# A change to a kernel

A Trainium2 kernel in raw Bass. Each change is traced through the code before it is run; then its result is given, and at the end why.

## The inputs

From the reference program:

~~~python
D_MODEL = 1024
BATCH = 1
SEQ = 512
DEPTH = 1
HEAD_DIM = 64
LRU_WIDTH = D_MODEL // 2
LRU_BLOCKS = 8
LRU_BLOCK_DIM = LRU_WIDTH // LRU_BLOCKS
CONV_WIDTH = 4
LRU_C = 8.0
NSA_HEADS = D_MODEL // 128
NSA_KV_HEADS = 2
NSA_GROUP = NSA_HEADS // NSA_KV_HEADS
NSA_WIDTH = NSA_HEADS * HEAD_DIM
NSA_KV_WIDTH = NSA_KV_HEADS * HEAD_DIM
CMP_LEN = 32
CMP_STRIDE = 16
SLC_LEN = 64
N_SELECT = 16
WINDOW = 512
SLC_Q_CHUNK = 32
FOX_HEADS = D_MODEL // 128
FOX_WIDTH = FOX_HEADS * HEAD_DIM
Q_BLOCK = 128
D_MIX = LRU_WIDTH + NSA_WIDTH + FOX_WIDTH
IN_SPLITS = (LRU_WIDTH, LRU_WIDTH,
             NSA_WIDTH, NSA_KV_WIDTH, NSA_KV_WIDTH, NSA_KV_WIDTH, NSA_KV_WIDTH, NSA_KV_WIDTH, NSA_KV_WIDTH,
             3 * NSA_HEADS, NSA_WIDTH,
             FOX_WIDTH, FOX_WIDTH, FOX_WIDTH, FOX_HEADS, FOX_WIDTH)
D_IN = sum(IN_SPLITS)
IN_OFFSETS = tuple(int(o) for o in np.cumsum(IN_SPLITS)[:-1])
NORM_EPS = 1e-6
NEG_INF = -1e30
FORCE_SCORE = 1e9
def setup_inputs(seed: int = 0) -> dict:
    key = jax.random.key(seed)
    ks = jax.random.split(key, 22)
    f32 = jnp.float32
    def nrm(k, shape, scale):
        return jax.random.normal(k, shape, f32) * scale
    L = DEPTH
    a0 = jax.random.uniform(ks[10], (L, LRU_WIDTH), f32, 0.9, 0.999)
    return {
        'x': nrm(ks[0], (BATCH, SEQ, D_MODEL), 1.0),
        'norm_g': 1.0 + nrm(ks[1], (L, D_MODEL), 0.1),
        'w_in': nrm(ks[2], (L, D_MODEL, D_IN), D_MODEL ** -0.5),
        'w_out': nrm(ks[3], (L, D_MIX, D_MODEL), D_MIX ** -0.5),
        'conv_w': nrm(ks[4], (L, CONV_WIDTH, LRU_WIDTH), CONV_WIDTH ** -0.5),
        'conv_b': nrm(ks[5], (L, LRU_WIDTH), 0.02),
        'lru_wa': nrm(ks[6], (L, LRU_BLOCKS, LRU_BLOCK_DIM, LRU_BLOCK_DIM), LRU_BLOCK_DIM ** -0.5),
        'lru_ba': nrm(ks[7], (L, LRU_WIDTH), 0.1),
        'lru_wx': nrm(ks[8], (L, LRU_BLOCKS, LRU_BLOCK_DIM, LRU_BLOCK_DIM), LRU_BLOCK_DIM ** -0.5),
        'lru_bx': nrm(ks[9], (L, LRU_WIDTH), 0.1),
        'lru_lambda': jnp.log(a0) - jnp.log1p(-a0),
        'nsa_q_g': 1.0 + nrm(ks[11], (L, HEAD_DIM), 0.1),
        'nsa_k_g': 1.0 + nrm(ks[12], (L, 3, HEAD_DIM), 0.1),
        'cmp_pe_k': nrm(ks[13], (L, CMP_LEN, HEAD_DIM), 0.1),
        'cmp_pe_v': nrm(ks[14], (L, CMP_LEN, HEAD_DIM), 0.1),
        'cmp_wk': nrm(ks[15], (L, CMP_LEN, HEAD_DIM, HEAD_DIM), (CMP_LEN * HEAD_DIM) ** -0.5),
        'cmp_wv': nrm(ks[16], (L, CMP_LEN, HEAD_DIM, HEAD_DIM), (CMP_LEN * HEAD_DIM) ** -0.5),
        'nsa_gate_b': nrm(ks[17], (L, 3 * NSA_HEADS), 0.1),
        'fox_q_g': 1.0 + nrm(ks[18], (L, HEAD_DIM), 0.1),
        'fox_k_g': 1.0 + nrm(ks[19], (L, HEAD_DIM), 0.1),
        'fox_f_b': 2.0 + nrm(ks[20], (L, FOX_HEADS), 0.5),
    }
def setup_inputs(seed=0):
    import zlib
    import numpy as np
    out = dict(_drawn_inputs(seed))
    spreads = {}
    factors = {'conv_b': 3.551,
     'lru_ba': 8.0,
     'lru_bx': 8.0,
     'nsa_q_g': 8.0,
     'nsa_k_g': 8.0,
     'cmp_pe_k': 8.0,
     'cmp_pe_v': 3.499,
     'nsa_gate_b': 8.0,
     'fox_q_g': 5.491,
     'fox_k_g': 5.369}
    for name, (base, spread) in spreads.items():
        noise = np.random.default_rng([zlib.crc32(name.encode()), seed]).standard_normal(out[name].shape)
        drawn = base * np.exp(spread * noise) if base else spread * noise
        out[name] = jnp.asarray(drawn.astype(out[name].dtype))
    for name, factor in factors.items():
        out[name] = (out[name] * factor).astype(out[name].dtype)
    return out
~~~

## The kernel

This version passes the check below. Parts that the changes do not touch are left out, as marked.

~~~python
from contextlib import ExitStack
import numpy as np
import concourse.bass as bass
from concourse import mybir
F32 = mybir.dt.float32
F32R = mybir.dt.float32r
BF16 = mybir.dt.bfloat16
ACT = mybir.ActivationFunctionType
ALU = mybir.AluOpType
AX = mybir.AxisListType
P = 128
SEQ, D = 512, 1024
HD = 64
KT = D // P
NT = SEQ // P
LRU_T = 512 // P
HEADS = 8
KVH = 2
GROUP = HEADS // KVH
CMP_LEN, CMP_STRIDE = 32, 16
N_CMP = (SEQ - CMP_LEN) // CMP_STRIDE + 1
CMP_PAD = 32
CONV = 4
D_MIX = 1536
ET = D_MIX // P
EPS = 1e-6
NEG = -1e30
CHUNKS = ([("u", j) for j in range(4)] + [("fg", 0), ("kc", 0), ("vc", 0), ("ks", 0), ("kw", 0)]
# ... lines 29 to 31 left out
N_IN = len(CHUNKS)
N_STREAM = N_IN + ET
AT = {x: c for c, x in enumerate(CHUNKS)}
NORMED = [c for c, (kind, _) in enumerate(CHUNKS) if kind in ("ks", "kw", "nq", "fq", "fk")]
TOKEN_MAJOR = ("vn", "vf")
NSA_END = AT["zl", 3] + 1
FOX_END = AT["zn", 3] + 1
RAW, HL = 3, 4
AHEAD = 3
T_LAG, V_LAG = 3, 5
S_RING, P_RING, PT_RING, M_RING = 4, 4, 3, 8
EARLY, MIDDLE = 1, 3
COLS = {"u": 0, "zl": 512, "nq": 1024, "kc": 1536, "vc": 1664, "ks": 1792, "vs": 1920, "kw": 2048, "vw": 2176,
        "gl": 2304, "zn": 2328, "fq": 2840, "fk": 3352, "vf": 3864, "fl": 4376, "zf": 4384}
CH = {}
_at = 0
for _n, _w in (("norm_g", KT), ("conv_w", CONV * LRU_T), ("conv_b", LRU_T), ("ba", LRU_T), ("bx", LRU_T),
               ("lam", LRU_T), ("nq_g", 1), ("kcmp_g", 1), ("ks_g", 1), ("kw_g", 1), ("fq_g", 1), ("fk_g", 1),
               ("fg_b", 1), ("pe_k", CMP_LEN // 2), ("pe_v", CMP_LEN // 2)):
    CH[_n] = _at
    _at += _w
CH_W = _at
IDENT, BLOCK, CAUSAL, CMPMASK, CONST_W = 0, P, 2 * P, 3 * P, 3 * P + NT * CMP_PAD
FIRST_Z = AT["zn", 0]
TAIL_AT = (AT["ks", 0], AT["ks", 0], AT["kw", 0], AT["nq", 0], AT["nq", 2], AT["vn", 0], AT["vn", 1], AT["vn", 1])
OUT_ORDER = (2, 0, 3, 1)
POOL_SQUARES = (1, 3)
VECTOR_SQUARES = tuple(k for k in range(KT) if k not in POOL_SQUARES)
GAIN = {"ks": "ks_g", "kw": "kw_g", "nq": "nq_g", "fq": "fq_g", "fk": "fk_g"}
def program(nc, xT, x_tok, w_in, w_out, chan, const, lru_w, cmp_w, out):
    ctx = ExitStack()
    with ctx:
        def sem(name):
            return ctx.enter_context(nc.semaphore(name))
        def sb(name, shape, dt=F32, where=ctx):
            return where.enter_context(nc.sbuf_tensor(name, shape, dt))
        raw = sb("raw", [P, RAW, D])
# ... lines 69 to 82 left out
        qr = sb("qr", [P, 2, SEQ])
# ... lines 84 to 140 left out
        bank = [ctx.enter_context(nc.psum_tensor(f"bank{i}", [P, SEQ], F32)) for i in range(8)]
        PROJ = (bank[6], bank[0], bank[1])
        AUX_A, AUX_B, MEAN = bank[2], bank[3], bank[4]
        NORM_W = bank[5]
        SCORE = (bank[4], bank[5], bank[6], bank[0])
        PT = (bank[7], bank[1])
        PTB = len(PT)
        OUT = (bank[2], bank[3])
# ... lines 149 to 151 left out
        raw_loaded = [sem(f"raw_loaded{i}") for i in range(RAW)]
        wh_ready, wl_ready, w_used = sem("wh_ready"), sem("wl_ready"), sem("w_used")
        xh_ready, xl_ready, x_sq = sem("xh_ready"), sem("xl_ready"), sem("x_sq")
        x_sq_pool, x_sq_used = sem("x_sq_pool"), sem("x_sq_used")
# ... lines 156 to 161 left out
        lam_act, csp_ready = sem("lam_act"), sem("csp_ready")
        zl_sig, zl_done, sel_ready = sem("zl_sig"), sem("zl_done"), sem("sel_ready")
        ones_ready = sem("ones_ready")
        lru_sqrt, lru_seed = sem("lru_sqrt"), sem("lru_seed")
        lru_ix, lru_ixs, lru_h = sem("lru_ix"), sem("lru_ixs"), sem("lru_h")
        fg_act, gates_T, gates_ready, c_ready = sem("fg_act"), sem("gates_T"), sem("gates_ready"), sem("c_ready")
        kv_shifted = [sem("kv_shifted_k"), sem("kv_shifted_v")]
        kv_pe_ready, cmp_prod = sem("kv_pe_ready"), sem("cmp_prod")
        cmp_evac, cmp_sq, cmp_mean, cmp_std = sem("cmp_evac"), sem("cmp_sq"), sem("cmp_mean"), sem("cmp_std")
        k_cmp_n, k_cmp_hr, k_cmp_ready = sem("k_cmp_n"), sem("k_cmp_hr"), sem("k_cmp_ready")
        v_cmp_T, v_cmp_ready = sem("v_cmp_T"), sem("v_cmp_ready")
        sq_ready, norm_mean, norm_seed = sem("sq_ready"), sem("norm_mean"), sem("norm_seed")
        normed, h_ready, l_ready, stacked = sem("normed"), sem("h_ready"), sem("l_ready"), sem("stacked")
        cmp_s, cmp_shift, cmp_exp, cmp_p = sem("cmp_s"), sem("cmp_shift"), sem("cmp_exp"), sem("cmp_p")
        cmp_pT, cmp_pT_sb, cmp_o, cmp_o_read = sem("cmp_pT"), sem("cmp_pT_sb"), sem("cmp_o"), sem("cmp_o_read")
        s_ready, max_ready, p_ready = sem("s_ready"), sem("max_ready"), sem("p_ready")
        pT_ready, pT_dve, pT_act = sem("pT_ready"), sem("pT_dve"), sem("pT_act")
        av_done, head_done = sem("av_done"), sem("head_done")
        oT_ready, z_sig, y_ready = sem("oT_ready"), sem("z_sig"), sem("y_ready")
        yh_ready, yl_ready = sem("yh_ready"), sem("yl_ready")
        out_sum, out_ready, res_loaded, stored = sem("out_sum"), sem("out_ready"), sem("res_loaded"), sem("stored")
        def chain(eng, name):
            s, n = sem(name), [0]
            def link(ins):
                n[0] += 1
                ins.then_inc(s, 1)
                eng().wait_ge(s, n[0])
            return link
        def proj_units(c):
            return sum(1 if k not in TOKEN_MAJOR else NT if j % 2 == 0 else 0 for k, j in CHUNKS[:c])
        def proj_bank(unit):
            first = max(proj_units(c) for c in (0, NSA_END, FOX_END) if proj_units(c) <= unit)
            return PROJ[(unit - first) % len(PROJ)]
        def wait_bank(eng, unit):
            if unit >= len(PROJ):
                eng.wait_ge(proj_read, unit - len(PROJ) + 1)
        def nth_normed(c):
            return NORMED.index(c)
        def stack_copies(c):
            return sum(0 if CHUNKS[x][0] in ("nq", "fq") else 4 for x in NORMED[:c])
        def pool_square(k):
            return (sq, work)[POOL_SQUARES.index(k)][:, :]
        def half_of(s):
            return slice(s * HD, (s + 1) * HD)
        def key_planes(c, s):
            kind, j = CHUNKS[c]
            if kind == "fk":
                return kh_fox[:, 2 * j + s, :], kl_fox[:, 2 * j + s, :]
            k = s + (KVH if kind == "kw" else 0)
            return kh_nsa[:, k, :], kl_nsa[:, k, :]
        def operand_parts(c, s):
            kind, j = CHUNKS[c]
            own, other = half_of(s), half_of(1 - s)
            if kind in ("nq", "fq"):
                q = (q_nsa if kind == "nq" else q_fox)[:, 2 * j + s, :]
                return q[own, :], q[other, :]
            return tuple(plane[own, :] for plane in key_planes(c, s))
        def wait_slot(eng, c):
            k = c - HL
            if k >= N_IN:
                eng.wait_ge(w_used, k - N_IN + 1)
            elif k >= 0:
                eng.wait_ge(proj_done, proj_units(k + 1))
        heads = [("nsa", h, b) for h in range(HEADS) for b in (1, 2)] + [("fox", h, 0) for h in range(HEADS)]
        NSA_UNITS, UNITS = 2 * HEADS * NT, len(heads) * NT
        def scores_of(u):
            group, h, b = heads[u // NT]
            if group == "nsa":
                k = 2 * (b - 1) + h // GROUP
                return q_nsa[:, h, :], kh_nsa[:, k, :], kl_nsa[:, k, :]
            return q_fox[:, h, :], kh_fox[:, h, :], kl_fox[:, h, :]
        def values_of(u):
            group, h, b = heads[u // NT]
            if group == "nsa":
                k = 2 * (b - 1) + h // GROUP
                return v_nsa[:, :, k * HD:(k + 1) * HD]
            return v_fox[:, :, h * HD:(h + 1) * HD]
        def by_token(ap):
            return ap.rearrange("p (t q) -> p t q", t=NT)
        def wait_pT(eng, u):
            if u % NT == NT - 1:
                eng.wait_ge(pT_act, u // NT + 1)
            else:
                eng.wait_ge(pT_dve, 3 * (u // NT) + u % NT + 1)
        def steps(first, last):
            return [(s, (lambda u: u if first <= u < last else None)) for s in range(first, last + V_LAG + 2)]
        block = ctx.enter_context(nc.Block())
        @block.sync
        def _(sp):
            def load_w(c):
                if c >= N_STREAM:
                    return
                if c >= RAW:
                    sp.wait_ge(wl_ready, c - RAW + 1)
                src = w_in[c] if c < N_IN else w_out[c - N_IN]
                sp.dma_start(raw[:, c % RAW, :], src).then_inc(raw_loaded[c % RAW], 16)
            def stack(c):
                n = nth_normed(c)
                sp.wait_ge(h_ready, 2 * n + 2)
                sp.wait_ge(l_ready, n + 1)
                for s in range(2):
                    own, other = half_of(s), half_of(1 - s)
                    for plane in key_planes(c, s):
                        sp.dma_start(plane[other, :].bitcast(F32), plane[own, :].bitcast(F32)).then_inc(stacked, 16)
            def pair_up(i):
                sp.wait_ge(proj_read, proj_units(AT["kc" if i == 0 else "vc", 0]) + 1)
                if i == 1:
                    sp.wait_ge(kv_pe_ready, 1)
                for g in range(KVH):
                    half = slice(g * HD, (g + 1) * HD)
                    sp.dma_start(kv_pair[0:HD, g, :], kv_cm[half, i, :]).then_inc(kv_shifted[i], 16)
                    sp.dma_start(kv_pair[HD:P, g, 0:SEQ - 1], kv_cm[half, i, 1:SEQ]).then_inc(kv_shifted[i], 16)
            sp.dma_start(chn[:, :], chan).then_inc(chan_loaded, 16)
            for k in range(KT):
                sp.dma_start(x_raw[:, k, :], xT[:, k, :]).then_inc(x_loaded[k], 16)
                if k == KT // 2 - 1:
                    load_w(0)
            load_w(1)
            load_w(2)
            sp.dma_start(cst[:, :], const).then_inc(const_loaded, 16)
            sp.dma_start(cmp_w_sb[:, :, :, :], cmp_w).then_inc(cmp_w_loaded, 16)
            load_w(3)
            sp.wait_ge(xl_ready, KT)
            sp.wait_ge(x_sq, len(VECTOR_SQUARES))
            sp.wait_ge(x_sq_pool, len(POOL_SQUARES))
            sp.dma_start(lru_w_sb[:, :, :, :], lru_w).then_inc(lru_w_loaded, 16)
            for c in range(4, N_STREAM + 6):
                load_w(c)
# ... lines 290 to 295 left out
                if c == N_IN + 4:
                    sp.wait_ge(proj_done, proj_units(N_IN))
                    sp.dma_start(x_res[:, :, :], x_tok).then_inc(res_loaded, 16)
            for n, t in enumerate(OUT_ORDER):
                sp.wait_ge(out_ready, 2 * (n + 1))
                sp.dma_start(out[t * P:(t + 1) * P, :], y_out[:, t, :]).then_inc(stored, 16)
            sp.wait_ge(stored, 16 * NT)
        @block.gpsimd
        def _(pool):
            nc.gpsimd.memset(ones[:, :], 1.0).then_inc(ones_ready, 1)
            nc.gpsimd.memset(eps1[:, :], EPS)
            nc.gpsimd.memset(half_eps[:, 0:1], -0.5 * EPS)
            nc.gpsimd.memset(half_eps[:, 1:2], -32 * EPS)
            nc.gpsimd.memset(eps64[:, :], 64 * EPS)
            nc.gpsimd.memset(one1[:, :], 1.0)
            nc.gpsimd.memset(c_parts[:, :], 0.0)
            nc.gpsimd.memset(k_cmp[:, :, :], 0.0)
            nc.gpsimd.memset(v_cmp[:, :, :], 0.0)
            nc.gpsimd.memset(v_blocks[:, :, :], 0.0).then_inc(small_consts, 1)
            for k in POOL_SQUARES:
                pool.wait_ge(x_loaded[k], 16)
                nc.gpsimd.tensor_tensor(pool_square(k), x_raw[:, k, :], x_raw[:, k, :], ALU.mult).then_inc(x_sq_pool, 1)
            for c in range(N_STREAM):
                pool.wait_ge(wh_ready, c + 1)
                nc.gpsimd.tensor_tensor(wl[:, c % HL, :], raw[:, c % RAW, :], wh[:, c % HL, :].bitcast(F32),
                                        ALU.subtract).then_inc(wl_ready, 1)
                j = c - AHEAD - 1
                if 0 <= j < LRU_T:
                    pool.wait_ge(lru_sig, 2 * j + 2)
                    nc.gpsimd.tensor_tensor(ig[:, j, :], ig[:, j, :], xc[:, j, :], ALU.mult).then_inc(lru_ix, 1)
                j = c - AHEAD - 1 - LRU_T
                if 0 <= j < LRU_T:
                    pool.wait_ge(lru_sqrt, j + 1)
                    pool.wait_ge(lru_ix, j + 1)
                    nc.gpsimd.tensor_tensor(ig[:, j, :], ig[:, j, :], u_pad[:, j, 0:SEQ],
                                            ALU.mult).then_inc(lru_ixs, 1)
        @block.scalar
        def _(act):
            link = chain(lambda: act, "act_chain")
            def split(c):
                if c >= N_STREAM:
                    return
                act.wait_ge(raw_loaded[c % RAW], 16 * (c // RAW + 1))
                wait_slot(act, c)
                act.activation(wh[:, c % HL, :], raw[:, c % RAW, :], ACT.Copy).then_inc(wh_ready, 1)
            def ch(name, j=0):
                return chn[:, CH[name] + j:CH[name] + j + 1]
            def rsqrt_seed(x, scale, y, y2, w, rows=P):
                big = scale != 1.0
                link(act.activation(y, x, ACT.Ln, bias=(eps64 if big else eps1)[0:rows, :], scale=scale))
                link(act.activation(y, y, ACT.Exp, scale=-0.5))
                act.activation(y2, y, ACT.Square)
                return act.activation(w, x, ACT.Identity, bias=half_eps[0:rows, int(big):int(big) + 1],
                                      scale=-0.5 * scale)
            def before(c):
                kind, j = CHUNKS[c]
                if kind == "u":
                    act.wait_ge(proj_read, proj_units(c) + 1)
                    act.activation(xc[:, j, :], u_pad[:, j, 0:SEQ], ACT.Identity, bias=ch("conv_b", j),
                                   scale=ch("conv_w", j)).then_inc(conv_first, 1)
                if kind == "zl":
                    act.wait_ge(proj_read, proj_units(c) + 1)
                    if j >= 1:
                        act.wait_ge(zl_done, j)
                    act.activation(sq[:, :], y_lru[:, j, :], ACT.Sigmoid).then_inc(zl_sig, 1)
                if c in NORMED:
                    act.wait_ge(proj_read, proj_units(c) + 1)
                    n = nth_normed(c)
                    if n >= 1:
                        act.wait_ge(norm_mean, n)
                    act.activation(sq[:, :], qr[:, n % 2, :], ACT.Square).then_inc(sq_ready, 1)
            def after(c):
                kind, j = CHUNKS[c]
# ... lines 369 to 377 left out
                if kind == "fg":
                    act.wait_ge(proj_read, proj_units(c) + 1)
                    b = ch("fg_b")
                    act.activation(std[0:64, :], qr[0:64, 0, :], ACT.Sigmoid, bias=b[0:64]).then_inc(fg_act, 1)
                    link(act.activation(sq[0:HEADS, :], qr[0:HEADS, 0, :], ACT.Abs, bias=b[0:HEADS]))
            def norm_seeds(c):
                kind = CHUNKS[c][0]
                if c in NORMED:
                    n = nth_normed(c)
                    act.wait_ge(norm_mean, n + 1)
                    eighth = kind in ("nq", "fq")
                    if n == 0:
                        act.wait_ge(c_ready, 1)
                    if n >= 1:
                        act.wait_ge(normed, n)
                    rsqrt_seed(MEAN[:, :], 64.0 if eighth else 1.0, std[:, :], work[:, :],
                               NORM_W[:, :]).then_inc(norm_seed, 1)
            def norm_high(c):
                kind, j = CHUNKS[c]
                if c in NORMED:
                    n = nth_normed(c)
                    act.wait_ge(normed, n + 1)
                    if kind == "fq" and j == 0:
                        act.wait_ge(s_ready, NSA_UNITS)
                    for s in range(2):
                        high, _ = operand_parts(c, s)
                        act.activation(high, qr[half_of(s), n % 2, :], ACT.Copy).then_inc(h_ready, 1)
            def read_tokens(c, first, last):
                kind, j = CHUNKS[c]
# ... lines 407 to 417 left out
            def z_gate(c):
                i = c - FIRST_Z
                act.wait_ge(proj_read, proj_units(c) + 1)
                if i >= 1:
                    act.wait_ge(y_ready, i)
                act.activation(sq[:, :], qr[:, i % 2, :], ACT.Sigmoid).then_inc(z_sig, 1)
            def unit_exp(u):
                v, t = divmod(u, NT)
                act.wait_ge(max_ready, u + 1)
                if u >= P_RING:
                    act.wait_ge(pT_ready, u - P_RING + 1)
                if v >= 3:
                    act.wait_ge(head_done, v - 2)
                n = (t + 1) * P
                act.activation(probs[:, u % P_RING, 0:n], SCORE[u % S_RING][:, 0:n], ACT.Exp,
                               bias=negmax[:, u % M_RING:u % M_RING + 1],
                               accum_out=rsum[:, v % 3, t:t + 1]).then_inc(p_ready, 1)
            def attention(first, last):
                for s, inside in steps(first, last):
                    u = inside(s - T_LAG)
                    if u is not None and u % NT == NT - 1:
                        act.wait_ge(pT_ready, u + 1)
                        if u >= PT_RING:
                            act.wait_ge(av_done, u - PT_RING + 1)
                        act.activation(pT[:, u % PT_RING, :], PT[u % PTB][:, :], ACT.Copy).then_inc(pT_act, 1)
                    if inside(s) is not None:
                        unit_exp(s)
# ... lines 445 to 456 left out
            split(1)
            act.wait_ge(x_sq_used, KT)
            act.activation(rstd_bc[:, :], MEAN[:, :], ACT.Sqrt, bias=eps1[:, :], scale=1.0 / D).then_inc(std_ready, 1)
            split(2)
# ... lines 461 to 519 left out
            for c in range(FOX_END, N_IN):
# ... lines 521 to 523 left out
                act.wait_ge(y_ready, i + 1)
                act.activation(yh[:, LRU_T + i, :], qr[:, i % 2, :], ACT.Copy).then_inc(yh_ready, 1)
            for e in range(ET):
                split(N_IN + e + AHEAD)
        @block.vector
        def _(dve):
            link = chain(lambda: dve, "dve_chain")
            def ch(name, j=0):
                return chn[:, CH[name] + j:CH[name] + j + 1]
            def evac(c):
# ... lines 534 to 537 left out
                dve.wait_ge(proj_done, unit + 1)
                rows = 64 if kind == "fg" else P
                if kind == "u":
                    dst = u_pad[:, j, CONV - 1:]
                elif kind == "zl":
                    dst = y_lru[:, j, :]
                elif kind in ("kc", "vc"):
                    dst = kv_cm[:, 0 if kind == "kc" else 1, :]
                elif kind == "fg":
                    dst = qr[0:64, 0, :]
                elif kind in ("zn", "zf"):
                    i = c - FIRST_Z
                    dst = qr[:, i % 2, :]
                    if i == 0:
                        dve.wait_ge(l_ready, len(NORMED))
                    elif kind == "zn" and i >= 2:
                        dve.wait_ge(y_ready, i - 1)
                    elif kind == "zf":
                        dve.wait_ge(yl_ready, LRU_T + max(i - 1, 4))
                else:
                    n = nth_normed(c)
                    dst = qr[:, n % 2, :]
                    if n >= 2:
                        dve.wait_ge(l_ready, n - 1)
                dve.tensor_tensor(dst, proj_bank(unit)[0:rows, :], rstd_bc[0:rows, :], ALU.mult).then_inc(proj_read, 1)
            def before(c):
                kind, j = CHUNKS[c]
                if kind in TOKEN_MAJOR:
                    return
                evac(c)
                if kind == "u":
                    for k in range(1, CONV):
                        if k == 1:
                            dve.wait_ge(conv_first, j + 1)
                        ins = dve.scalar_tensor_tensor(xc[:, j, :], u_pad[:, j, k:k + SEQ],
                                                       ch("conv_w", k * LRU_T + j), xc[:, j, :], ALU.mult, ALU.add)
                        if k < CONV - 1:
                            link(ins)
                        else:
                            ins.then_inc(conv_done, 1)
            def lru_output(j):
                dve.wait_ge(zl_sig, j + 1)
                dve.tensor_tensor(y_lru[:, j, :], y_lru[:, j, :], sq[:, :], ALU.mult).then_inc(zl_done, 1)
                dve.wait_ge(zl_done, j + 1)
                dve.wait_ge(lru_h, j + 1)
                link(dve.tensor_tensor(y_lru[:, j, :], y_lru[:, j, :], u_pad[:, j, 0:SEQ], ALU.mult))
            def after(c):
                kind, j = CHUNKS[c]
                if c in NORMED:
                    n = nth_normed(c)
                    dve.wait_ge(norm_seed, n + 1)
                    link(dve.tensor_tensor(work[:, :], work[:, :], NORM_W[:, :], ALU.mult))
                    link(dve.scalar_tensor_tensor(std[:, :], work[:, :], 1.5, std[:, :], ALU.add, ALU.mult))
                    dve.scalar_tensor_tensor(qr[:, n % 2, :], qr[:, n % 2, :], ch(GAIN[kind]), std[:, :], ALU.mult,
                                             ALU.mult).then_inc(normed, 1)
                    for s in range(2):
                        high, low = operand_parts(c, s)
                        dve.wait_ge(h_ready, 2 * n + s + 1)
                        ins = dve.tensor_tensor(low, qr[half_of(s), n % 2, :], high.bitcast(F32), ALU.subtract)
                    ins.then_inc(l_ready, 1)
            def forget_gates():
                f = qr[0:HEADS, 0, :]
                a, b = qr[0:HEADS, 1, :], work[0:HEADS, :]
                mid = a.bitcast(BF16)[:, 0:SEQ]
                dve.wait_ge(fg_act, 2)
                link(dve.tensor_scalar(f, f, ch("fg_b")[0:HEADS], 0.0, ALU.add, ALU.min))
                link(dve.tensor_tensor(f, f, sq[0:HEADS, :], ALU.subtract))
                link(dve.memset(a, 1.0))
                link(dve.tensor_tensor_scan(b, a, f, 0.0, ALU.mult, ALU.subtract))
                dve.wait_ge(small_consts, 1)
                link(dve.tensor_copy(c_parts[0:HEADS, :], b))
                link(dve.tensor_tensor(b, b, c_parts[0:HEADS, :], ALU.subtract))
                link(dve.tensor_copy(mid, b))
                link(dve.tensor_tensor(b, b, mid, ALU.subtract))
                dve.tensor_copy(c_parts[32:32 + HEADS, :], mid)
                dve.tensor_copy(c_parts[64:64 + HEADS, :], b).then_inc(c_ready, 1)
            def branch_gates():
                dve.wait_ge(gates_T, 1)
                dve.tensor_copy(gates[:, :, :], AUX_A[:, 0:NT * 64].rearrange("p (t c) -> p t c", t=NT)
                                [:, :, 32:32 + 3 * HEADS]).then_inc(gates_ready, 1)
            def lru_tail(j, half):
                t, h, g, d = tau[:, j, :], u_pad[:, j, 0:SEQ], ig[:, j, :], xc[:, j, :]
                if half == 0:
                    dve.wait_ge(lru_seed, j + 1)
                    dve.wait_ge(lru_ixs, j + 1)
                    link(dve.scalar_tensor_tensor(h, t, 1.0, d, ALU.add, ALU.mult))
                    link(dve.scalar_tensor_tensor(d, h, 2.0, d, ALU.subtract, ALU.mult))
                    return
                link(dve.scalar_tensor_tensor(t, t, 1.0, d, ALU.subtract, ALU.mult))
                link(dve.scalar_tensor_tensor(g, g, -1.0, d, ALU.mult, ALU.mult))
                dve.tensor_tensor_scan(h, t, g, 0.0, ALU.mult, ALU.add).then_inc(lru_h, 1)
            def pair_pe(i):
                dve.wait_ge(kv_shifted[i], 64)
                if i == 1:
                    dve.wait_ge(cmp_prod, 1)
                pairs = kv_pair[:, :, :].rearrange("p g (n j two) -> p g n j two", j=8, two=2)
                for part in range(2):
                    o = CH["pe_k" if i == 0 else "pe_v"] + 8 * part
                    for g in range(KVH):
                        pe_row = chn[:, o:o + 8].unsqueeze(1).broadcast_to([P, SEQ // 16, 8])
                        ins = dve.tensor_tensor(kv_pe[:, part, g, :, :], pairs[:, g, :, :, 0], pe_row, ALU.add)
                ins.then_inc(kv_pe_ready, 1)
            def cmp_out(i):
                dve.wait_ge(cmp_prod, i + 1)
                dve.wait_ge(small_consts, 1)
                src = (AUX_A if i == 0 else AUX_B)[0:HD, 0:KVH * CMP_PAD].rearrange("p (g n) -> p g n", g=KVH)
                dve.tensor_copy((k_cmp if i == 0 else v_cmp)[:, :, 0:N_CMP], src[:, :, 0:N_CMP]).then_inc(cmp_evac, 1)
            def cmp_norm():
                dve.wait_ge(cmp_std, 1)
                kc, ks, ky, kw = (x[:, :, :].rearrange("p g n -> p (g n)") for x in (k_cmp, k_cmp_sq, k_cmp_y, k_cmp_w))
                link(dve.tensor_tensor(ks, ks, kw, ALU.mult))
                link(dve.scalar_tensor_tensor(ky, ks, 1.5, ky, ALU.add, ALU.mult))
                dve.scalar_tensor_tensor(kc, kc, ch("kcmp_g")[0:HD], ky, ALU.mult, ALU.mult).then_inc(k_cmp_n, 1)
                dve.wait_ge(k_cmp_hr, 2)
                for half in (slice(0, HD), slice(HD, P)):
                    dve.tensor_tensor(k_cmp_l[half, :, :], k_cmp[:, :, :], k_cmp_h[0:HD, :, :].bitcast(F32),
                                      ALU.subtract).then_inc(k_cmp_ready, 1)
            def cmp_values():
                dve.wait_ge(v_cmp_T, 1)
                for g in range(KVH):
                    for r in range(GROUP):
                        dve.tensor_copy(v_blocks[32 * r:32 * r + 32, g, r * HD:(r + 1) * HD],
                                        AUX_B[0:CMP_PAD, g * HD:(g + 1) * HD]).then_inc(v_cmp_ready, 1)
            def cmp_probs(t):
                s3 = SCORE[t % 2][:, 0:HEADS * CMP_PAD].rearrange("p (h n) -> p h n", h=HEADS)
                p3 = qr[:, t % 2, 0:HEADS * CMP_PAD].rearrange("p (h n) -> p h n", h=HEADS)
                mask = cst[:, CMPMASK + t * CMP_PAD:CMPMASK + (t + 1) * CMP_PAD]
                mx, sm, rc = (cmp_stat[:, i, :] for i in range(3))
                dve.wait_ge(cmp_s, t + 1)
                if t == 0:
                    dve.wait_ge(l_ready, 6)
                if t >= 2:
                    dve.wait_ge(cmp_pT, t - 1)
                link(dve.tensor_tensor(p3, s3, mask.unsqueeze(1).broadcast_to([P, HEADS, CMP_PAD]), ALU.add))
                link(dve.tensor_reduce(mx, p3, AX.X, ALU.max))
                link(dve.tensor_scalar(mx, mx, NEG / 10, None, ALU.max))
                dve.tensor_tensor(p3, p3, mx.unsqueeze(2).broadcast_to([P, HEADS, CMP_PAD]),
                                  ALU.subtract).then_inc(cmp_shift, 1)
                if t >= 1:
                    cmp_out_read(t - 1)
                    lru_output(t - 1)
                dve.wait_ge(cmp_exp, t + 1)
                link(dve.tensor_reduce(sm, p3, AX.X, ALU.add))
# ... lines 681 to 685 left out
            def cmp_transposed(t):
                dve.wait_ge(cmp_pT, t + 1)
                if t == 0:
                    dve.wait_ge(normed, 6)
                if t >= 1:
                    dve.wait_ge(cmp_o, t)
                dve.tensor_copy(std[:, 0:2 * P], PT[0][:, 0:2 * P]).then_inc(cmp_pT_sb, 1)
            def cmp_out_read(t):
                dve.wait_ge(cmp_o, t + 1)
                dve.tensor_copy(o_nsa[:, t, :], OUT[t % 2][:, :]).then_inc(cmp_o_read, 1)
            def z_times_o(c):
                i = c - FIRST_Z
                z = qr[:, i % 2, :]
                dve.wait_ge(oT_ready, i + 1)
                dve.wait_ge(z_sig, i + 1)
                link(dve.tensor_tensor(z, z, sq[:, :], ALU.mult))
                o = by_token(OUT[i % 2][:, :])
                if i < 4:
                    dst = o_nsa[:, :, i * P:(i + 1) * P]
                else:
                    dst = by_token(z)
                dve.tensor_tensor(dst, by_token(z), o, ALU.mult).then_inc(y_ready, 1)
# ... lines 708 to 749 left out
            for k in range(KT):
                dve.wait_ge(x_loaded[k], 16)
                if k in VECTOR_SQUARES:
                    i = VECTOR_SQUARES.index(k)
                    if i >= 2:
                        dve.wait_ge(x_sq_used, VECTOR_SQUARES[i - 2] + 1)
                    dve.tensor_tensor(qr[:, i % 2, :], x_raw[:, k, :], x_raw[:, k, :], ALU.mult).then_inc(x_sq, 1)
                dve.wait_ge(xh_ready, k + 1)
                dve.scalar_tensor_tensor(xl[:, k, :], x_raw[:, k, :], ch("norm_g", k), xh[:, k, :].bitcast(F32),
                                         ALU.mult, ALU.subtract).then_inc(xl_ready, 1)
            dve.wait_ge(const_loaded, 16)
            dve.tensor_copy(ident_b[:, :], ident)
# ... lines 762 to 771 left out
            dve.tensor_scalar(csp[:, 0, :], csp[:, 0, :], 4.0, None, ALU.mult).then_inc(csp_ready, 1)
            dve.wait_ge(x_sq_used, KT)
            dve.memset(u_pad[:, :, 0:CONV - 1], 0.0)
            dve.wait_ge(std_ready, 1)
# ... lines 776 to 814 left out
            for e in range(LRU_T + 4):
                dve.wait_ge(yh_ready, e + 1)
                if e < LRU_T:
                    dve.tensor_tensor(yl[:, e, :], y_lru[:, e, :], yh[:, e, :].bitcast(F32),
                                      ALU.subtract).then_inc(yl_ready, 1)
                else:
                    i = e - LRU_T
                    dve.tensor_tensor(by_token(yl[:, e, :]), o_nsa[:, :, i * P:(i + 1) * P],
                                      by_token(yh[:, e, :].bitcast(F32)), ALU.subtract).then_inc(yl_ready, 1)
            for c in range(FOX_END, N_IN):
                i = c - FIRST_Z
# ... lines 826 to 828 left out
                dve.tensor_tensor(yl[:, LRU_T + i, :], qr[:, i % 2, :], yh[:, LRU_T + i, :].bitcast(F32),
                                  ALU.subtract).then_inc(yl_ready, 1)
            dve.wait_ge(res_loaded, 16)
            for n, t in enumerate(OUT_ORDER):
# ... lines 833 to 838 left out
        def _(pe):
            def project(c):
                kind, j = CHUNKS[c]
                slot = c % HL
                if kind in TOKEN_MAJOR:
                    if j % 2:
                        return
                    pe.wait_ge(wl_ready, c + 2)
                    hi = wh[:, slot:slot + 2, :].rearrange("p s (k c) -> p k s c", k=KT)
                    lo = wl[:, slot:slot + 2, :].rearrange("p s (k c) -> p k s c", k=KT)
                    for t in range(NT):
                        unit = proj_units(c) + t
                        wait_bank(pe, unit)
                        dst = proj_bank(unit)[:, 0:2 * P].rearrange("p (s c) -> p s c", s=2)
                        toks = slice(t * P, (t + 1) * P)
                        for k in range(KT):
                            pe.matmul(dst, xh[:, k, toks], hi[:, k], start=(k == 0), stop=False)
                            pe.matmul(dst, xh[:, k, toks], lo[:, k], start=False, stop=False)
                            mm = pe.matmul(dst, xl[:, k, toks], hi[:, k], start=False, stop=(k == KT - 1))
                        mm.then_inc(proj_done, 1)
                        if t == 0:
                            head_mean(c - 1)
                    return
                unit = proj_units(c)
                wait_bank(pe, unit)
                pe.wait_ge(wl_ready, c + 1)
                m = 64 if kind == "fg" else P
                dst = proj_bank(unit)[0:m, :]
                for k in range(KT):
                    if k == KT // 2 and c - 1 in NORMED:
                        head_mean(c - 1)
                    if c == 0:
                        pe.wait_ge(xl_ready, k + 1)
                    hi, lo = wh[:, slot, k * P:k * P + m], wl[:, slot, k * P:k * P + m]
                    pe.matmul(dst, hi, xh[:, k, :], start=(k == 0), stop=False)
                    pe.matmul(dst, hi, xl[:, k, :], start=False, stop=False)
                    mm = pe.matmul(dst, lo, xh[:, k, :], start=False, stop=(k == KT - 1))
                mm.then_inc(proj_done, 1)
            def head_mean(c):
                n = nth_normed(c)
                pe.wait_ge(sq_ready, n + 1)
                if n >= 1:
                    pe.wait_ge(norm_seed, n)
                pe.matmul(MEAN[:, :], block_mean, sq[:, :], start=True, stop=True).then_inc(norm_mean, 1)
            def gates_of(j):
                pe.wait_ge(conv_done, j + 1)
                if j >= 1:
                    pe.wait_ge(lru_sig, 2 * j)
                if j == 0:
                    pe.wait_ge(lru_w_loaded, 16)
                pe.matmul(AUX_A[:, :], lru_w_sb[:, 0, j, :], xc[:, j, :], start=True, stop=True)
                pe.matmul(AUX_B[:, :], lru_w_sb[:, 1, j, :], xc[:, j, :], start=True, stop=True)\
                    .then_inc(lru_gates, 1)
            def compress(i):
                pe.wait_ge(kv_pe_ready, i + 1)
                pe.wait_ge(cmp_w_loaded, 16)
                dst = (AUX_A if i == 0 else AUX_B)[0:HD, 0:KVH * CMP_PAD].rearrange("p (g n) -> p g n", g=KVH)
                for j in range(CMP_LEN // 2):
                    part = j // 8
                    mm = pe.matmul(dst[:, :, 0:N_CMP], cmp_w_sb[:, i, j, :],
                                   kv_pe[:, part, :, part:part + N_CMP, j % 8],
                                   start=(j == 0), stop=(j == CMP_LEN // 2 - 1))
                mm.then_inc(cmp_prod, 1)
            def cmp_scores(t):
                if t == 0:
                    pe.wait_ge(k_cmp_ready, 2)
                    pe.wait_ge(l_ready, 6)
                    pe.wait_ge(stacked, 16 * stack_copies(6))
                    pe.wait_ge(normed, 6)
                if t >= 2:
                    pe.wait_ge(cmp_shift, t - 1)
                for h in range(HEADS):
                    dst = SCORE[t % 2][:, h * CMP_PAD:(h + 1) * CMP_PAD]
                    q = q_nsa[:, h, t * P:(t + 1) * P]
                    pe.matmul(dst, q, k_cmp_h[:, h // GROUP, :], start=True, stop=False)
                    mm = pe.matmul(dst, q, k_cmp_l[:, h // GROUP, :], start=False, stop=True)
                mm.then_inc(cmp_s, 1)
            def cmp_transpose(t):
                pe.wait_ge(cmp_p, t + 1)
                if t >= 1:
                    pe.wait_ge(cmp_pT_sb, t)
                for g in range(KVH):
                    mm = pe.transpose(PT[0][:, g * P:(g + 1) * P], qr[:, t % 2, g * P:(g + 1) * P], ident)
                mm.then_inc(cmp_pT, 1)
            def cmp_values(t):
                pe.wait_ge(cmp_pT_sb, t + 1)
                if t == 0:
                    pe.wait_ge(v_cmp_ready, KVH * GROUP)
                if t >= 2:
                    pe.wait_ge(cmp_o_read, t - 1)
                for g in range(KVH):
                    mm = pe.matmul(OUT[t % 2][:, g * GROUP * HD:(g + 1) * GROUP * HD], std[:, g * P:(g + 1) * P],
                                   v_blocks[:, g, :], start=True, stop=True)
                mm.then_inc(cmp_o, 1)
            def unit_scores(u):
# ... lines 934 to 940 left out
                if u in (2, NSA_UNITS + 2):
                    pe.wait_ge(proj_read, proj_units(NSA_END if u == 2 else FOX_END) - 1)
                if u in (3, NSA_UNITS + 3):
                    pe.wait_ge(proj_read, proj_units(NSA_END if u == 3 else FOX_END))
                dst, q = SCORE[u % S_RING], q[:, t * P:(t + 1) * P]
                pe.matmul(dst[:, 0:n], q, kh[:, 0:n], start=True, stop=False)
# ... lines 947 to 950 left out
            def unit_transpose(u):
                pe.wait_ge(p_ready, u + 1)
                if u >= PTB:
                    wait_pT(pe, u - PTB)
                for j in range(u % NT + 1):
                    cols = slice(j * P, (j + 1) * P)
                    mm = pe.transpose(PT[u % PTB][:, cols], probs[:, u % P_RING, cols], ident)
                mm.then_inc(pT_ready, 1)
# ... lines 959 to 972 left out
            def attention(first, last):
                for s, inside in steps(first, last):
                    if s == 3:
                        cmp_values(NT - 1)
                    if s == last + T_LAG:
                        project(NSA_END if last == NSA_UNITS else FOX_END)
                    if inside(s) is not None:
                        unit_scores(s)
                    if inside(s - T_LAG) is not None:
                        unit_transpose(s - T_LAG)
                    if inside(s - V_LAG) is not None:
                        unit_values(s - V_LAG)
            pe.wait_ge(ones_ready, 1)
            for k in range(KT):
                if k in POOL_SQUARES:
                    pe.wait_ge(x_sq_pool, POOL_SQUARES.index(k) + 1)
                    square = pool_square(k)
                else:
                    i = VECTOR_SQUARES.index(k)
                    pe.wait_ge(x_sq, i + 1)
                    square = qr[:, i % 2, :]
                pe.matmul(MEAN[:, :], ones[:, :], square, start=(k == 0),
                          stop=(k == KT - 1)).then_inc(x_sq_used, 1)
            for c in range(NSA_END):
                if c == AT["zl", 0]:
                    cmp_scores(0)
                project(c)
                if c >= 1 and CHUNKS[c - 1][0] == "u":
                    gates_of(CHUNKS[c - 1][1])
                if c == AT["kc", 0]:
                    pe.wait_ge(rstd_ready, 1)
                    pe.wait_ge(const_loaded, 16)
                    pe.wait_ge(lru_sig, 2 * LRU_T)
                    for t in range(NT):
                        mm = pe.transpose(AUX_B[:, t * P:(t + 1) * P], rstd_bc[:, t * P:(t + 1) * P], ident)
                    mm.then_inc(rstd_T, 1)
                if c == AT["vc", 0]:
                    pe.wait_ge(fg_act, 1)
                    for t in range(NT):
                        mm = pe.transpose(AUX_A[:, t * 64:(t + 1) * 64], std[0:64, t * P:(t + 1) * P], ident[0:64, 0:64])
                    mm.then_inc(gates_T, 1)
                if c == AT["kw", 0]:
                    pe.wait_ge(gates_ready, 1)
                    compress(0)
                if c == AT["nq", 1]:
                    pe.wait_ge(rcol_ready, 1)
                    compress(1)
# ... lines 1020 to 1028 left out
                if CHUNKS[c][0] == "zl":
                    t = CHUNKS[c][1]
                    cmp_transpose(t)
                    if t < NT - 1:
                        cmp_scores(t + 1)
                        cmp_values(t)
            attention(0, NSA_UNITS)
            def o_transposed(c):
                i = c - FIRST_Z
                if i >= 2:
                    pe.wait_ge(y_ready, i - 1)
                src = o_nsa if i < 4 else o_fox
                for t in range(NT):
                    mm = pe.transpose(OUT[i % 2][:, t * P:(t + 1) * P], src[:, t, (i % 4) * P:(i % 4 + 1) * P], ident)
                mm.then_inc(oT_ready, 1)
            for c in range(NSA_END, FOX_END):
                if c == NSA_END + 2:
                    wait_pT(pe, NSA_UNITS - 1)
                if c == FIRST_Z:
                    pe.wait_ge(head_done, 2 * HEADS)
                if c > NSA_END:
                    project(c)
                if CHUNKS[c][0] == "zn":
                    o_transposed(c)
            pe.wait_ge(l_ready, len(NORMED))
            pe.wait_ge(stacked, 16 * stack_copies(len(NORMED)))
            pe.wait_ge(normed, len(NORMED))
            pe.wait_ge(c_ready, 1)
            attention(NSA_UNITS, UNITS)
            for c in range(FOX_END, N_IN):
                if c == FOX_END + 2:
                    wait_pT(pe, UNITS - 1)
                if c > FOX_END:
                    project(c)
                if c == FOX_END:
                    pe.wait_ge(head_done, len(heads))
                o_transposed(c)
            for e in range(ET):
                c = N_IN + e
                pe.wait_ge(wl_ready, c + 1)
                pe.wait_ge(yl_ready, e + 1)
                for n, t in enumerate(OUT_ORDER):
                    if e == 0:
                        pe.wait_ge(proj_read, proj_units(N_IN))
                        if n == NT - 1:
                            pe.wait_ge(y_ready, 8)
# ... lines 1075 to 1099 left out
    def put(name, a):
        a = np.asarray(a)
        chan[0:a.shape[0], CH[name]:CH[name] + a.shape[1]] = a
# ... lines 1103 to 1127 left out
def constants():
    c = np.zeros((P, CONST_W), np.float32)
    i = np.arange(P)
    c[:, IDENT:IDENT + P] = np.eye(P)
    c[:, BLOCK:BLOCK + P] = (i[:, None] // HD == i[None, :] // HD) / HD
    c[:, CAUSAL:CAUSAL + P] = np.where(i[None, :] > i[:, None], NEG, 0.0)
    n = np.arange(CMP_PAD)
    for t in range(NT):
        seen = (n[None, :] * CMP_STRIDE + CMP_LEN - 1 <= (t * P + i)[:, None]) & (n[None, :] < N_CMP)
        c[:, CMPMASK + t * CMP_PAD:CMPMASK + (t + 1) * CMP_PAD] = np.where(seen, 0.0, NEG)
    return c
def kernel(**inputs):
# ... lines 1140 to 1143 left out
    for name, a in pack(**{k: np.asarray(v) for k, v in inputs.items()}).items():
        a = np.ascontiguousarray(a)
        arrays[f"in_{name}"] = a
        args.append(nc.dram_tensor(f"in_{name}", a.shape, mybir.dt.from_np(a.dtype), kind="ExternalInput").ap())
    y = nc.dram_tensor("out_y", (SEQ, D), F32, kind="ExternalOutput").ap()
# ... lines 1149 to 1152 left out
~~~

## The check

Each version is built for the chip and then run in the instruction-level simulator with its race detector on. The run must end, and the outputs must be finite and agree with the reference within bounds. A version can fail by a data race, a semaphore race, a deadlock, NaN or inf, wrong values, a read of memory that it has not written, or a refusal by the build. The simulator fills memory that was never written with NaN and refuses most reads of bytes that still belong to an earlier tile. The race detector takes semaphore waits and drains, with what follows from them, as order. Queue order serves between TensorE's matmuls and transposes, except in the row-tile case below; on another engine it does not order a compute instruction's write after an earlier compute instruction's read, whatever the distance. It also counts as data races, when nothing orders them, two engines on one PSUM bank and 32-partition quadrant, reads included; two matmuls from different row tiles of one tiling mode into one bank and quadrant; and two Pool instructions in which different Q7 cores both read or both write the same 16 partitions, the cores being counted from each operand's start partition. A wait on an engine's compute instruction covers its earlier compute instructions. Most reads of SBUF or PSUM bytes last written under another tensor's name are refused, padding included.

## Change 1, to the kernel above

~~~diff
--- before.py
+++ after.py
@@ -53,7 +53,7 @@
 CH_W = _at
 IDENT, BLOCK, CAUSAL, CMPMASK, CONST_W = 0, P, 2 * P, 3 * P, 3 * P + NT * CMP_PAD
 FIRST_Z = AT["zn", 0]
-TAIL_AT = (AT["ks", 0], AT["ks", 0], AT["kw", 0], AT["nq", 0], AT["nq", 2], AT["vn", 0], AT["vn", 1], AT["vn", 1])
+TAIL_AT = (AT["ks", 0], AT["ks", 0], AT["kw", 0], AT["nq", 0], AT["nq", 1], AT["nq", 1], AT["nq", 2], AT["nq", 2])
 OUT_ORDER = (2, 0, 3, 1)
 POOL_SQUARES = (1, 3)
 VECTOR_SQUARES = tuple(k for k in range(KT) if k not in POOL_SQUARES)
@@ -171,6 +171,7 @@
         k_cmp_n, k_cmp_hr, k_cmp_ready = sem("k_cmp_n"), sem("k_cmp_hr"), sem("k_cmp_ready")
         v_cmp_T, v_cmp_ready = sem("v_cmp_T"), sem("v_cmp_ready")
         sq_ready, norm_mean, norm_seed = sem("sq_ready"), sem("norm_mean"), sem("norm_seed")
+        q_low_half = sem("q_low_half")
         normed, h_ready, l_ready, stacked = sem("normed"), sem("h_ready"), sem("l_ready"), sem("stacked")
         cmp_s, cmp_shift, cmp_exp, cmp_p = sem("cmp_s"), sem("cmp_shift"), sem("cmp_exp"), sem("cmp_p")
         cmp_pT, cmp_pT_sb, cmp_o, cmp_o_read = sem("cmp_pT"), sem("cmp_pT_sb"), sem("cmp_o"), sem("cmp_o_read")
@@ -201,6 +202,14 @@
             return sum(0 if CHUNKS[x][0] in ("nq", "fq") else 4 for x in NORMED[:c])
         def pool_square(k):
             return (sq, work)[POOL_SQUARES.index(k)][:, :]
+        def low_on_pool(c):
+            return 0 <= c < N_IN and CHUNKS[c][0] == "nq" and CHUNKS[c][1] < 3
+        def wait_low(eng, n):
+            on_pool = sum(low_on_pool(c) for c in NORMED[:n])
+            if n > on_pool:
+                eng.wait_ge(l_ready, n - on_pool)
+            if on_pool:
+                eng.wait_ge(q_low_half, 2 * on_pool)
         def half_of(s):
             return slice(s * HD, (s + 1) * HD)
         def key_planes(c, s):
@@ -258,7 +267,7 @@
             def stack(c):
                 n = nth_normed(c)
                 sp.wait_ge(h_ready, 2 * n + 2)
-                sp.wait_ge(l_ready, n + 1)
+                wait_low(sp, n + 1)
                 for s in range(2):
                     own, other = half_of(s), half_of(1 - s)
                     for plane in key_planes(c, s):
@@ -319,6 +328,16 @@
                 pool.wait_ge(wh_ready, c + 1)
                 nc.gpsimd.tensor_tensor(wl[:, c % HL, :], raw[:, c % RAW, :], wh[:, c % HL, :].bitcast(F32),
                                         ALU.subtract).then_inc(wl_ready, 1)
+                k = c - AHEAD - 1
+                if low_on_pool(k):
+                    n = nth_normed(k)
+                    pool.wait_ge(wl_ready, c + 1)
+                    for s in range(2):
+                        high, low = operand_parts(k, s)
+                        pool.wait_ge(h_ready, 2 * n + s + 1)
+                        ins = nc.gpsimd.tensor_tensor(low, qr[half_of(s), n % 2, :], high.bitcast(F32), ALU.subtract)
+                        ins.then_inc(q_low_half, 1)
+                        pool.wait_ge(q_low_half, 2 * CHUNKS[k][1] + s + 1)
                 j = c - AHEAD - 1
                 if 0 <= j < LRU_T:
                     pool.wait_ge(lru_sig, 2 * j + 2)
@@ -549,7 +568,7 @@
                     i = c - FIRST_Z
                     dst = qr[:, i % 2, :]
                     if i == 0:
-                        dve.wait_ge(l_ready, len(NORMED))
+                        wait_low(dve, len(NORMED))
                     elif kind == "zn" and i >= 2:
                         dve.wait_ge(y_ready, i - 1)
                     elif kind == "zf":
@@ -558,7 +577,7 @@
                     n = nth_normed(c)
                     dst = qr[:, n % 2, :]
                     if n >= 2:
-                        dve.wait_ge(l_ready, n - 1)
+                        wait_low(dve, n - 1)
                 dve.tensor_tensor(dst, proj_bank(unit)[0:rows, :], rstd_bc[0:rows, :], ALU.mult).then_inc(proj_read, 1)
             def before(c):
                 kind, j = CHUNKS[c]
@@ -590,11 +609,12 @@
                     link(dve.scalar_tensor_tensor(std[:, :], work[:, :], 1.5, std[:, :], ALU.add, ALU.mult))
                     dve.scalar_tensor_tensor(qr[:, n % 2, :], qr[:, n % 2, :], ch(GAIN[kind]), std[:, :], ALU.mult,
                                              ALU.mult).then_inc(normed, 1)
-                    for s in range(2):
+                    for s in range(2) if not low_on_pool(c) else ():
                         high, low = operand_parts(c, s)
                         dve.wait_ge(h_ready, 2 * n + s + 1)
                         ins = dve.tensor_tensor(low, qr[half_of(s), n % 2, :], high.bitcast(F32), ALU.subtract)
-                    ins.then_inc(l_ready, 1)
+                        if s == 1:
+                            ins.then_inc(l_ready, 1)
             def forget_gates():
                 f = qr[0:HEADS, 0, :]
                 a, b = qr[0:HEADS, 1, :], work[0:HEADS, :]
@@ -665,7 +685,7 @@
                 mx, sm, rc = (cmp_stat[:, i, :] for i in range(3))
                 dve.wait_ge(cmp_s, t + 1)
                 if t == 0:
-                    dve.wait_ge(l_ready, 6)
+                    wait_low(dve, 6)
                 if t >= 2:
                     dve.wait_ge(cmp_pT, t - 1)
                 link(dve.tensor_tensor(p3, s3, mask.unsqueeze(1).broadcast_to([P, HEADS, CMP_PAD]), ALU.add))
@@ -867,6 +887,8 @@
                 for k in range(KT):
                     if k == KT // 2 and c - 1 in NORMED:
                         head_mean(c - 1)
+                    if k == KT // 2 and c == AT["zl", 0]:
+                        cmp_scores(0)
                     if c == 0:
                         pe.wait_ge(xl_ready, k + 1)
                     hi, lo = wh[:, slot, k * P:k * P + m], wl[:, slot, k * P:k * P + m]
@@ -902,7 +924,7 @@
             def cmp_scores(t):
                 if t == 0:
                     pe.wait_ge(k_cmp_ready, 2)
-                    pe.wait_ge(l_ready, 6)
+                    wait_low(pe, 6)
                     pe.wait_ge(stacked, 16 * stack_copies(6))
                     pe.wait_ge(normed, 6)
                 if t >= 2:
@@ -994,8 +1016,6 @@
                 pe.matmul(MEAN[:, :], ones[:, :], square, start=(k == 0),
                           stop=(k == KT - 1)).then_inc(x_sq_used, 1)
             for c in range(NSA_END):
-                if c == AT["zl", 0]:
-                    cmp_scores(0)
                 project(c)
                 if c >= 1 and CHUNKS[c - 1][0] == "u":
                     gates_of(CHUNKS[c - 1][1])
@@ -1050,7 +1070,7 @@
                     project(c)
                 if CHUNKS[c][0] == "zn":
                     o_transposed(c)
-            pe.wait_ge(l_ready, len(NORMED))
+            wait_low(pe, len(NORMED))
             pe.wait_ge(stacked, 16 * stack_copies(len(NORMED)))
             pe.wait_ge(normed, len(NORMED))
             pe.wait_ge(c_ready, 1)
~~~

### Trace

1. The hunks, in order.
   - `TAIL_AT`: the last four entries move from nq2, vn0, vn1, vn1 to nq1, nq1, nq2, nq2. This moves `lru_tail` work on `tau`, `u_pad`, `ig`, `xc`.
   - New semaphore `q_low_half`, and helpers `low_on_pool` (nq 0, 1, 2) and `wait_low`.
   - `stack`: the `l_ready` wait becomes `wait_low`.
   - Pool loop: the low halves of nq0 to nq2 are computed there, reading `qr` and `q_nsa` and writing `q_nsa`.
   - `evac`, two waits: now `wait_low`.
   - DVE `after`: the low loop is skipped for Pool chunks.
   - `cmp_probs`, PE `cmp_scores`, PE before fox attention: `wait_low`.
   - `cmp_scores(0)` moves from before `project(zl0)` to its k == 4, on bank 4.

2. Numbering. Printed: u 0-3, fg 4, kc 5, vc 6, ks 7, kw 8. The rest of `CHUNKS` is left out. The constants (`l_ready, 6`, `stack_copies(6)`, the old `TAIL_AT`) fit nq0-3 = 9-12, vn 13-14, zl 15-18, so ks, kw, nq0..nq3 have n = 0..5. The steps below use these numbers.

3. Do the counts in `wait_low` agree with the increments? n=2: no Pool chunk, `l_ready` 2. n=3: one, `l_ready` 2 and `q_low_half` 2. n=4: 2 and 4. n=5: 2 and 6. n=6: 3 and 6. DVE increments `l_ready` for ks, kw, then nq3, giving 3. Pool increments `q_low_half` twice per chunk, 6 in all. For every later n, three chunks are subtracted and `q_low_half` stays 6. Each semaphore has one incrementing engine, in order, so the counts agree. `for s in range(2) if not low_on_pool(c) else ()` parses as a conditional iterable.

4. Pool operands. For s=0, inputs are `qr[0:64]` and `q_nsa[0:64]`, output `q_nsa[64:128]`; s=1 is the mirror. All are SBUF, both inputs start together, and shapes are [64, 512]. The operands are those DVE used, and Pool already performs the same high/low subtract for `wl`. Nothing touches PSUM, which Pool cannot reach.

5. Do different Q7 cores meet on the same partitions without order? Counted from the operand start, cores 0-3 serve partitions 64-127 here, while cores 4-7 serve them in the `wl` subtract. The Trainium skill's GPSIMD page says consecutive Pool instructions are no barrier between cores. Here `pool.wait_ge(wl_ready, c + 1)` waits for this trip's `wl`, and that covers earlier Pool work. After each half comes a wait on `2 * CHUNKS[k][1] + s + 1`: 1, 2 for nq0, 3, 4 for nq1, 5, 6 for nq2. The s=1 op and the next `wl` therefore start after completion. At c = 13, 14, 15 the LRU branches have j ≥ 5 and do nothing.

6. Inputs of the Pool op. `h_ready` 2n+s+1 is 5, 6 for nq0 and 9, 10 for nq2. Act increments it in `norm_high` after `normed` n+1, so both DVE's final `qr` and Act's high half have landed.

7. Reuse of `qr`. Pool reads slot 0 for n=2; `evac` of n=4 writes slot 0 after `wait_low(dve, 3)`, that is `q_low_half` 2. Slot 1, n=3: `evac` of n=5 waits for 4. Slot 0, n=4: the next printed writer is `cmp_probs(0)`, after `wait_low(dve, 6)`, that is 6. Act's read in `norm_high` is covered too, since Pool's s=1 waited for both highs.

8. DVE lost its `h_ready` waits for nq0-2, which also ordered it after its own `normed` instruction. Can the next use of `std` or `work` race? The next `after` waits `norm_seed` n+2, and Act's `norm_seeds` for n+1 first executes `act.wait_ge(normed, n + 1)`. The order returns through Act before DVE touches `work` or `std`. The intervening `evac` writes the same `qr` slot, but behind `wait_low(dve, n - 1)`, whose `q_low_half` Pool gives only after `h_ready`, which Act gives after `normed`. After nq3 DVE again waits for `h_ready` itself. `cmp_transposed` waits `normed` 6 before writing `std`.

9. Readers of the low halves. `cmp_scores(0)` waits for `l_ready` 3 and `q_low_half` 6; later cmp scores and NSA attention follow it on PE. The fq0 high writes wait for `s_ready`, which PE signals after that, so any overlap of `q_fox` with `q_nsa` stays ordered.

10. Can Pool stall in a cycle? Pool at c=13 holds after `wl` 13 for nq0's high. That needs `project(9)`, `head_mean(9)` inside `project(10)`, Act seeds, DVE `normed` and `norm_high`: `wl_ready` up to 11, already given. At c=14, nq1 needs `project(11)`; at c=15, nq2 needs `project(12)` with `wl_ready` 13. All are earlier trips.
    The reverse edge: `evac(12)` waits for Pool trip 14, which needs `wh_ready` 15. `split(14)` needs `project(10)` done, and its load needs `wl_ready` 12. With `AHEAD` = 3 that split belongs to Act's step 11, before Act needs `evac(12)`. Act's loop is left out, so its exact place is not confirmed.

11. `cmp_scores(0)` inside `project(zl0)`. It writes bank 4, and the projection accumulates in bank 6, 0 or 1. The PSUM page limits a `start` clear to the written bank, so the open group keeps its bits. MEAN on bank 4 was last read by Act before `norm_seed` 6, hence before `normed` 6, which is still waited for. Bank 5 is free by the same wait. `cmp_transpose(0)` follows `project`, so PE still issues the scores first.

12. Does the later place delay something it depends on? `project(15)` first waits `wl_ready` 16, which Pool gives at trip 15 before holding for nq2. `wait_bank` needs an early vn unit read. `read_tokens` and its call order are left out; none of the printed vn reading depends on `cmp_s`. The scores then need nq0-2 from Pool, already traced as reachable, and nq3 from DVE. `head_mean(12)` runs within `project(13)` at t == 0, so `normed` 6 can arrive.

13. `TAIL_AT`. Each half waits or is linked: half 0 waits `lru_seed` j+1 and `lru_ixs` j+1 and links both its writes; half 1 links before the scan. Read in pair order, j=3 now needs `lru_ixs` 4 at nq2 (c=11). Pool gives that on trip 11, after `wh_ready` 12 and `lru_sqrt` 4, none behind DVE's `evac(12)` in the printed code. Where Act signals `lru_seed` is left out, as is the DVE loop that reads `TAIL_AT`. `lru_h` arriving earlier harms no printed consumer.

14. Weighing. No printed access is left unordered, and the counts agree. The riskiest new access is Pool's read of `qr` against the next `evac`, closed by `wait_low(dve, n - 1)`; the mixed-core Pool accesses are closed by `pool.wait_ge(wl_ready, c + 1)` and the `q_low_half` waits. What remains is a possible hang if the hidden Act order places `lru_seed` or a split later than supposed. The forecast is a pass.

Verdict before the run: it passes the check (chance of passing: 80 in 100).

### Result

The version passed the check.

## Why change 1 passed

A near version failed with a data race:

~~~text
RaceCondition: Serialization hazard (Pool instruction with Q7 core 4 writing SBUF partitions 64-79 then Pool instruction with Q7 core 0 writing SBUF partitions 64-79): the earlier instruction is Pool instruction #39 and engine Pool is only synchronized with Pool instructions through #34 when the current instruction issues; two Q7 cores both reading, or both writing, the same 16 SBUF partitions at the same time can corrupt data and hang the Pool engine (seen on trn2 hardware). Make the Pool engine wait for the earlier instruction's completion before it issues the current one.
Earlier instruction:
[cut]
~~~

From that version to this one (the hunks that bear on the fault; 7 others are left out):

~~~diff
--- before.py
+++ after.py
@@ -172,4 +172,5 @@
         v_cmp_T, v_cmp_ready = sem("v_cmp_T"), sem("v_cmp_ready")
         sq_ready, norm_mean, norm_seed = sem("sq_ready"), sem("norm_mean"), sem("norm_seed")
+        q_low_half = sem("q_low_half")
         normed, h_ready, l_ready, stacked = sem("normed"), sem("h_ready"), sem("l_ready"), sem("stacked")
         cmp_s, cmp_shift, cmp_exp, cmp_p = sem("cmp_s"), sem("cmp_shift"), sem("cmp_exp"), sem("cmp_p")
@@ -325,9 +332,11 @@
                 if low_on_pool(k):
                     n = nth_normed(k)
+                    pool.wait_ge(wl_ready, c + 1)
                     for s in range(2):
                         high, low = operand_parts(k, s)
                         pool.wait_ge(h_ready, 2 * n + s + 1)
                         ins = nc.gpsimd.tensor_tensor(low, qr[half_of(s), n % 2, :], high.bitcast(F32), ALU.subtract)
-                    ins.then_inc(l_ready, 1)
+                        ins.then_inc(q_low_half, 1)
+                        pool.wait_ge(q_low_half, 2 * CHUNKS[k][1] + s + 1)
                 j = c - AHEAD - 1
                 if 0 <= j < LRU_T:
~~~

The riskiest place is Pool running on the same partitions with differently numbered Q7 cores. The `wl` subtract starts at partition 0, so core 4 writes partitions 64-79. The s=0 half writes `low` from start partition 64, so core 0 writes 64-79. Queue order on Pool does not separate the cores; the GPSIMD page says so, and the message treats two cores writing the same 16 partitions as a hazard.

`pool.wait_ge(wl_ready, c + 1)` keeps the first pair apart. `wl_ready` is incremented by that very subtract, so the half starts after it completes. `pool.wait_ge(q_low_half, 2 * CHUNKS[k][1] + s + 1)` then holds the next trip's `wl` subtract until both halves are done.

The near version had neither wait. Its message, core 4 then core 0 writing 64-79, fits only a full-height operation followed by an s=0 half: likely instruction #39 is the `wl` subtract of the same trip. Its `h_ready` wait orders only older Pool work, consistent with "only synchronized with Pool instructions through #34". The near version also let Pool increment `l_ready`, which DVE increments too; whether that alone fails was not run.

On a chip. No chip run of this version is shown, and a pass in the simulator leaves that open.

The trace in hindsight. Step 5 decided it: it named cores 0-3 against cores 4-7 on partitions 64-127 and closed the pair with the `wl_ready` and `q_low_half` waits. The recount holds: `q_low_half` reaches 2, 4, 6, `l_ready` reaches 3 at n=6, and `h_ready` is 5, 6 for nq0 and 9, 10 for nq2. Step 2 infers the chunk numbers from a partly left-out list. Steps 10, 12 and 13 lean on left-out Act and DVE order; the pass settles their doubt about a hang in the simulator, for the order of `split`, `lru_seed` and `read_tokens`.

To carry over. When half-height work starting at partition 64 moves onto Pool beside full-height work, count Q7 cores from each operand's start partition and look for a Pool wait that covers the earlier Pool instruction, or a drain, before and after the moved work.
